# A change to a kernel

A Trainium2 kernel in Tile. Each change is traced through the code before it is run; then its result is given, and at the end why.

## The inputs

From the reference program:

~~~python
D_MODEL = 1024
BATCH = 1
SEQ = 1024
DEPTH = 1
DEC_BATCH = 8
DEC_SEQ = 1
PAST_LEN = 2048
PAGE_SIZE = 128
HEAD_DIM = 64
HEADS_PER_GROUP = 4
DIL_GROUPS = ((128, 1), (512, 4), (2048, 16))
N_ATTN_HEADS = HEADS_PER_GROUP * len(DIL_GROUPS)
QKV_W = N_ATTN_HEADS * HEAD_DIM
ATTN_OUT = HEADS_PER_GROUP * HEAD_DIM
Q_BLOCK = 128
NUM_BUCKETS = 32
MAX_DISTANCE = 2048
D_INNER = 2 * D_MODEL
SSD_HEAD_DIM = 64
SSD_HEADS = D_INNER // SSD_HEAD_DIM
SSD_GROUPS = 8
D_STATE = 128
D_CONV = 4
CONV_DIM = D_INNER + 2 * SSD_GROUPS * D_STATE
SSD_CHUNK = 128
D_FF = 4 * D_MODEL
EPS = 1e-6
N_IN = 3 * QKV_W + D_INNER + CONV_DIM + SSD_HEADS + 2 * D_MODEL
kernel_name = 'hybrid_dilated_attn_ssd_decoder_step'
~~~

The reference program's inputs, by name, type and shape:

~~~text
x_prompt: float32 [1, 1024, 1024]
x_sample: float32 [8, 1, 1024]
cache_kv_g0: float32 [1, 8, 128, 2, 4, 64]
cache_kv_g1: float32 [1, 8, 512, 2, 4, 64]
cache_kv_g2: float32 [1, 8, 2048, 2, 4, 64]
state_ssm: float32 [1, 8, 32, 64, 128]
state_conv: float32 [1, 8, 3, 4096]
c_prompt: float32 [1, 1024]
c_sample: float32 [8, 1024]
rel_bias: float32 [32, 12]
w_ada: float32 [1, 1024, 6144]
b_ada: float32 [1, 6144]
norm1_g: float32 [1, 1024]
norm2_g: float32 [1, 1024]
w_in: float32 [1, 1024, 10528]
conv_w: float32 [1, 4, 4096]
conv_b: float32 [1, 4096]
dt_bias: float32 [1, 32]
a_log: float32 [1, 32]
d_skip: float32 [1, 32]
ssd_norm_g: float32 [1, 2048]
w_o_attn: float32 [1, 256, 1024]
w_o_ssd: float32 [1, 2048, 1024]
w_out: float32 [1, 1024, 1024]
w_up: float32 [1, 1024, 4096]
w_down: float32 [1, 4096, 1024]
final_g: float32 [1024]
~~~

## The kernel

This version passes the check below. Parts that the changes do not touch are left out, as marked.

~~~python
import math
from contextlib import ExitStack
import concourse.bass as bass
import concourse.tile as tile
from concourse import mybir
F32 = mybir.dt.float32
F32R = mybir.dt.float32r
I32 = mybir.dt.int32
AF = mybir.ActivationFunctionType
OP = mybir.AluOpType
AX = mybir.AxisListType
PSUM = bass.MemoryType.PSUM
DRAM = bass.MemoryType.DRAM
D = 1024
S = 1024
NB = 8
NT = S + NB
CH = [(0, 384), (384, 384), (768, 264)]
GROUPS = [(128, 1), (512, 4), (2048, 16)]
EPS = 1e-6
# ... lines 21 to 23 left out
R_BADA, R_N1, R_N2, R_CB, R_SG = 0, 48, 56, 64, 96
def dap(src, offset, ap):
    return bass.AP(tensor=src.tensor, offset=src.offset + offset, ap=ap)
# ... lines 27 to 31 left out
def _trunk(ctx, tc, nc, I, O):
    V, A, P, T = nc.vector, nc.scalar, nc.gpsimd, nc.tensor
    dma = nc.sync.dma_start
    ctx.enter_context(tc.manual_schedule(engines={mybir.EngineType.PE}))
    consts = ctx.enter_context(tc.tile_pool(name="consts", bufs=1))
    dram = ctx.enter_context(tc.tile_pool(name="dram", bufs=1, space=DRAM))
    psum = ctx.enter_context(tc.tile_pool(name="psum", bufs=1, space=PSUM))
    wp = ctx.enter_context(tc.tile_pool(name="wp", bufs=1))
    hp_ = ctx.enter_context(tc.tile_pool(name="hp", bufs=1))
    def ps_mm():
        return psum.tile([128, 512], F32, name="mm", tag="mm", bufs=3)
    def ps_():
        return psum.tile([128, 512], F32, name="ps", tag="ps", bufs=5)
# ... lines 45 to 49 left out
    w_in, w_ada, w_oa, w_os, w_out, w_up, w_dn = (
        I[n].rearrange("o a b -> (o a) b") for n in
        ('w_in', 'w_ada', 'w_o_attn', 'w_o_ssd', 'w_out', 'w_up', 'w_down'))
    lastw = [None]
    raws = [(wp, 3)]
    def load_raw(src, r0, kt, c0, n, pool=None, bufs=None):
        if not pool:
            raws.append(raws.pop(0))
            pool, bufs = raws[-1]
        raw = pool.tile([128, 512], F32, name="wraw", tag="wraw", bufs=bufs)
        raw = raw[:, :kt * n].rearrange("p (a b) -> p a b", a=kt)
        cols = src.shape[1]
        lastw[0] = dma(raw, dap(src, r0 * cols + c0, [[cols, 128], [128 * cols, kt], [1, n]]))
        return raw
    def load_w(src, r0, kt, c0, n, side=False, into=None, raw=None):
        if raw is None:
            raw = load_raw(src, r0, kt, c0, n)
        if into:
            hi, lo = into
        elif side:
            hi = wp.tile([128, 256], F32R, name="shi", tag="shi", bufs=2)
            lo = wp.tile([128, 256], F32R, name="slo", tag="slo", bufs=2)
        else:
            hi = wp.tile([128, 512], F32R, name="whi", tag="whi", bufs=4)
            lo = wp.tile([128, 512], F32R, name="wlo", tag="wlo", bufs=4)
        hi, lo = (x[:, :kt * n].rearrange("p (a b) -> p a b", a=kt) for x in (hi, lo))
        A.copy(hi, raw)
        P.tensor_tensor(lo, raw, hi, op=OP.subtract)
        return hi, lo
    class Dense:
        def __init__(self, src, r0, c0, n, x, evac, pre=None, halo=0):
            self.a = (src, r0, c0, n, x, evac, pre)
            self.halo = halo
            self.units = self.raw = None
# ... lines 84 to 89 left out
        def load(self, into=None, kt=4):
            if self.units is None:
                self.fetch(kt)
                src, r0, c0, n, *_ = self.a
                self.units = [None] * self.nk
                for i, raw in enumerate(self.raw):
                    k = i * self.kt
                    u = min(self.kt, self.nk - k)
                    hi, lo = load_w(src, 0, u, c0, n, into=into[i] if into else None, raw=raw)
                    self.units[k:k + u] = [(hi[:, i, :], lo[:, i, :]) for i in range(u)]
        def steps(self):
            src, r0, c0, n, x, evac, pre = self.a
            if pre:
                pre()
            xh, xl = x if isinstance(x, tuple) else x()
            nk = len(xh)
            for ci, (t0, nt) in enumerate(CH):
                idle = 0
                while gated[0] and live[ci // 2] >= CKB[ci // 2] - 1 and idle < 20:
                    clock[0] += 1
                    idle = 0 if pump(2) else idle + 1
                ps = ps_mm()
                m = nt + (self.halo if ci else 0)
                for k in range(nk):
                    wh, wl = self.units[k]
                    a, b = xh[k][ci], xl[k][ci]
                    T.matmul(ps[:n, :m], wh, a, start=(k == 0), stop=False)
                    T.matmul(ps[:n, :m], wh, b, start=False, stop=False)
                    T.matmul(ps[:n, :m], wl, a, start=False, stop=(k == nk - 1))
                evac(ci, t0, nt, ps)
                yield
    sides = []
    live = [0, 0]
    gated = [0]
    clock = [0]
    def rest(n):
        t = clock[0] + n
        while clock[0] < t:
            yield 'wait'
    def pump(n):
        done = 0
        while n > 0:
            for g in list(sides):
                r = next(g, 'end')
                if r == 'end':
                    sides.remove(g)
                if r != 'wait':
                    break
            else:
                return done
            n -= 1
            done += 1
        return done
    def drain():
        while sides:
            clock[0] += 1
            pump(2)
    nxt = []
    def run(jobs, pace=0.0, after=None, ahead=1):
        credit = 0.0
        jobs = list(jobs)
        for i, job in enumerate(jobs):
            job.load()
            if i + 1 < len(jobs):
                jobs[i + 1].load()
            elif after is not None:
                after.load()
            for j in jobs[i + 2:i + 1 + ahead]:
                j.fetch()
            for _ in job.steps():
                clock[0] += 1
                credit += pace
                k = int(credit)
                credit -= k
                pump(k)
    cst = consts.tile([128, 257], F32, name="cst")
    dma(cst, I['c_masks'])
    ident, tri, ones = cst[:, :128], cst[:, 128:256], cst[:, 256:]
    vecT = consts.tile([128, 112], F32, name="vecT")
# ... lines 169 to 176 stand in the diff
    dcy = consts.tile([128, 8, 32], F32, name="dcy")
# ... lines 178 to 183 stand in the diff
    ac_d = dram.tile([2, 32, 1024], F32, name="ac_d")
    HALO = 4
    hx_ = h_tiles(HALO)
    hh, hl = hx_
    h_ = tuple([[t[:, HALO if ci else 0:] for ci, t in enumerate(r)] for r in x] for x in hx_)
    def rsqrt_cols(y, v, t):
        V.tensor_scalar(y.bitcast(I32), v.bitcast(I32), -0.5, 1597463007.0, op0=OP.mult, op1=OP.add)
        for _ in range(3):
            V.tensor_tensor(t, v, y, op=OP.mult)
# ... lines 193 to 241 stand in the diff
            T.matmul(ps[:, i:i + 1], sq[:, i * 128:(i + 1) * 128], ones, start=True, stop=True)
        r = pool.tile([128, 3, 3], F32, name="rstd", tag="rstd", bufs=2)
# ... lines 244 to 342 stand in the diff
        return ckp.tile([128, (384, 264)[k]], dt, name="ck", tag=f"ck{k}", bufs=CKB[k])
    def abig():
        return at.tile([128, NT], F32, name="big", tag="big", bufs=12)
    def bias_side():
        relb = dp.tile([33, 12], F32, name="relb")
        V.memset(relb, -1e30)
        dma(relb[:32], I['rel_bias'])
        ohs = []
        for g in range(3):
            ohs.append(dp.tile([33, 384], F32, name="oh", tag="oh", bufs=2))
            dma(ohs[g], I['c_onehot'][:, g, :])
        yield from rest(2)
        for g in range(3):
            oh = ohs[g]
            for h in range(4 * g, 4 * g + 4):
                ps = ps_()
                T.matmul(ps[:, :384], relb[:, h:h + 1].to_broadcast([33, 128]), oh, start=True, stop=True)
# ... lines 360 to 365 stand in the diff
        g, t = divmod(u, 2)
        dil = GROUPS[g][1]
# ... lines 368 to 373 stand in the diff
                n = min(S, t0 + nt) - t0
                i0 = t0 // dil
                o = dst[:, :S].rearrange("p (r i) -> p i r", r=dil)[:, i0:i0 + n // dil, :]
                i = ps[:, :n].rearrange("p (i r) -> p i r", r=dil)
                if w == 0:
                    A.mul(o, i, 0.125)
                elif w == 1:
                    A.copy(o, i)
                else:
                    V.tensor_copy(o, i)
                if nt > n:
                    if w == 0:
                        V.tensor_scalar(dst[:, S:], ps[:, n:nt], 0.125, None, op0=OP.mult)
                    else:
                        V.tensor_copy(dst[:, S:], ps[:, n:nt])
                    if w == 2:
                        tiles.append('made')
# ... lines 391 to 399 stand in the diff
        ko = O[f'kv_g{g}_prompt']
        bias = at.tile([128, 2, 256], F32, name="bias", tag="bias", bufs=2)
        h0 = 4 * g + 2 * t
        if g < 2:
            dma(bias, dap(rep_d, h0 * 128 * 384 + 127, [[383, 128], [128 * 384, 2], [1, 256]]))
        else:
            V.memset(bias, -1e30)
            for r in range(2):
                dma(bias[r * 64:(r + 1) * 64, :, r * 64:(r + 1) * 64],
                    dap(rep_d, h0 * 128 * 384 + 255, [[383, 64], [128 * 384, 2], [1, 64]]))
# ... lines 410 to 414 left out
        def tok(j):
            kout = j == 7 if g == 0 else (j % 2 == 1 if g == 1 else True)
            kv = vtok[j] = at.tile([128, 2, 128], F32, name="kv", tag="kv", bufs=5)
            ps = ps_()
            T.transpose(ps[:, 128:256], vt[:, j * 128:(j + 1) * 128], ident)
            if not kout:
                A.copy(kv[:, 1, :], ps[:, 128:256])
                return
            T.transpose(ps[:, 0:128], kt[:, j * 128:(j + 1) * 128], ident)
            A.copy(kv.rearrange("p k c -> p (k c)"), ps[:, :256])
# ... lines 425 to 432 left out
        def scores(j):
            nk = 128 * len(kbs[j])
            b0 = 128 if (g < 2 and nk == 128) else 0
            st = sts[j] = at.tile([128, 2, 256], F32, name="st", tag="st", bufs=4)
# ... lines 437 to 448 left out
            for hb in range(2):
                A.activation(st[:, hb, :nk], st[:, hb, :nk], AF.Exp, bias=nm[:, hb:hb + 1],
                             accum_out=lm[:, hb:hb + 1])
        def turn(j):
            ps = ps_()
            n = len(kbs[j])
            for kb in range(n):
                for hb in range(2):
                    i = 2 * kb + hb
                    T.transpose(ps[:, i * 128:(i + 1) * 128], sts[j][:, hb, kb * 128:(kb + 1) * 128], ident)
            pt = pts[j] = at.tile([128, 4, 128], F32, name="pt", tag="pt", bufs=2)
            (A.copy if j % 2 else V.tensor_copy)(pt.rearrange("p a b -> p (a b)")[:, :256 * n], ps[:, :256 * n])
        def values(j):
            ps = ps_()
# ... lines 463 to 470 left out
            base = u * NT * 132
            if g == 0:
                dma(dap(att_d, base + j * 128 * 132, [[132, 128], [1, 132]]), o)
            elif g == 1:
                dma(dap(att_d, base + ((j // 2) + (j % 2) * 512) * 132, [[4 * 132, 128], [1, 132]]), o)
            else:
                for r in range(2):
                    dma(dap(att_d, base + (2 * j + r) * 132, [[16 * 132, 64], [1, 132]]),
                        o[r * 64:(r + 1) * 64])
        yield from rest(1)
        for j in range(11):
            if j < 8:
                scores(j)
                tok(j)
            if j == 0:
                row = at.tile([8, 3, 128], F32, name="row", tag="row", bufs=1)
                ps = ps_()
                for w in range(3):
                    T.transpose(ps[:8, w * 128:(w + 1) * 128], tiles[w][:, S:], ident)
                V.tensor_copy(row.rearrange("p k c -> p (k c)"), ps[:8, :384])
                dma(dap(qkv_d, g * 8 * 768 + t * 128, [[768, 8], [256, 3], [1, 128]]), row)
                dma(dap(O[f'kv_g{g}_sample'], (off - 1) * 512 + t * 128, [[off * 512, 8], [256, 2], [1, 128]]),
                    row[:, 1:3, :])
                rowed.add(u)
            if 2 <= j < 10:
                turn(j - 2)
# ... lines 497 to 503 stand in the diff
        yield from rest(1)
        win, dil = GROUPS[g]
        off = min(win, 2048)
        cache = I[f'cache_kv_g{g}']
        row = dc.tile([8, 3, 256], F32, name="row", tag="row", bufs=1)
        dma(row.rearrange("p k c -> p (k c)"), qkv_d[g])
        bd = dc.tile([8, 4, 129], F32, name="bd", tag="bd", bufs=1)
        dma(bd, dap(rep_d, g * 4 * 128 * 384 + 127, [[384, 8], [128 * 384, 4], [1, 129]]))
        sc = dc.tile([128, 4, 8], F32, name="sc", tag="sc", bufs=1)
        for b in range(8):
            qb = dc.tile([128, 256], F32, name="qb", tag="qb", bufs=2)
            dma(qb, dap(qkv_d, (g * 8 + b) * 768, [[0, 128], [1, 256]]))
            kc = dc.tile([128, 256], F32, name="kc", tag="kc", bufs=4)
            dma(kc, dap(cache, b * off * 512, [[dil * 512, 128], [1, 256]]))
            P.tensor_tensor(kc, kc, qb, op=OP.mult)
            V.tensor_reduce(sc[:, :, b], kc.rearrange("p (h d) -> p h d", h=4), axis=AX.X, op=OP.add)
            if b % 2:
                yield from rest(1)
        yield from rest(2)
# ... lines 523 to 527 left out
        ps = ps_()
# ... lines 529 to 535 left out
        V.tensor_reduce(mx, sm, axis=AX.X, op=OP.max)
        V.tensor_copy(so_[:, :, 130:132], mx.rearrange("p (t h) -> p t h", t=2))
        V.tensor_scalar(sn[:, 4:8], mx, -1.0, None, op0=OP.mult)
        for h in range(4):
            A.activation(sm[:, h, :], sm[:, h, :], AF.Exp, bias=sn[:, 4 + h:5 + h],
                         accum_out=so_[:, h // 2, 128 + h % 2:129 + h % 2])
        yield from rest(3)
        ps = ps_()
# ... lines 544 to 570 left out
        ps = ps_()
# ... lines 572 to 579 left out
    def dt_side(dp):
        raw = dtraw
# ... lines 582 to 589 left out
        ps = ps_()
# ... lines 591 to 595 left out
        pv = ps[:, :288].rearrange("p (c h) -> p c h", h=32)
# ... lines 597 to 604 left out
        V.tensor_scalar(t, u, 2.0, None, op0=OP.add)
        V.reciprocal(t, t)
        V.tensor_tensor(t, t, u, op=OP.mult)
        V.tensor_tensor(t2, t, t, op=OP.mult)
# ... lines 609 to 611 left out
        V.scalar_tensor_tensor(p, p, 1.0, t, op0=OP.add, op1=OP.mult)
        V.tensor_scalar(x, x, 0.0, None, op0=OP.max)
        V.scalar_tensor_tensor(dtk, p, 2.0, x, op0=OP.mult, op1=OP.add)
# ... lines 615 to 640 left out
        ps = ps_()
# ... lines 642 to 648 left out
        ps = ps_()
# ... lines 650 to 659 left out
    def z_jobs(gi, tl):
        jobs = []
        for t in range(2):
            tl['z'].append([None] * 3)
            def evac(ci, t0, nt, ps, t=t):
                dst = tl['z'][t][ci] = ck(nt, 1)
                th = sa.tile([128, 384], F32, name="th", tag="th", bufs=2)
# ... lines 667 to 671 left out
    def x_jobs(gi, tl):
        chans = [gi * 256, gi * 256 + 128, 2048 + gi * 128, 3072 + gi * 128]
        st = {}
        def fin():
            pt = ps_()
# ... lines 677 to 686 left out
        for i, ch in enumerate(chans):
            f = ch // 128
            tl['x'].append([None] * 3)
            def evac(ci, t0, nt, ps, i=i, f=f):
                n = min(S, t0 + nt) - t0
                w = [cwT[:, k, f:f + 1] for k in range(4)]
                bias = vecT[:, R_CB + f:R_CB + f + 1]
# ... lines 694 to 701 left out
                if nt > n:
                    V.scalar_tensor_tensor(acc[:, n:nt], ps[:, x0 + n:x0 + nt], w[3], cvs[:, f, :],
                                           op0=OP.mult, op1=OP.add)
                    if i == 0:
                        st['last'] = sa.tile([128, 4, 11], F32, name="last", tag="last", bufs=2)
                    A.copy(st['last'][:, i, :], ps[:, x0 + n - 3:x0 + nt])
                th = sa.tile([128, 384], F32, name="th", tag="th", bufs=2)
# ... lines 709 to 715 left out
    def ssd_sides(gi, tl):
# ... lines 717 to 721 left out
        def decode():
            while tl['nx'] < 12:
                yield 'wait'
# ... lines 725 to 727 left out
            rb = sa.tile([11, 256], F32, name="rb", tag="tail", bufs=2)[:8].rearrange("p (k n) -> p k n", k=2)
# ... lines 729 to 734 left out
            def load(bh):
                if bh > 3:
                    return
                bc = sd.tile([128, 2, 2, 128], F32, name="bc", tag="bc", bufs=2)
                dma(bc, dap(bc_d, gi * 2048 + bh * 256, [[0, 128], [1024, 2], [128, 2], [1, 128]]))
                hs_ = []
                for t in range(2):
                    r0 = bh * 2 * 262144 + (4 * gi + 2 * t) * 8192
                    hst = sd.tile([128, 2, 128], F32, name="hst", tag="hst", bufs=3)
                    dma(hst, dap(ws, r0, [[128, 128], [262144, 2], [1, 128]]))
                    hs_.append((r0, hst))
                got[bh] = bc, hs_
# ... lines 747 to 767 left out
        A_, S_ = {}, {}
        D_ = {}
        def load(c):
            if c > 7:
                return
            ar = D_[c] = sd.tile([128, 4, 128], F32, name="ar", tag="ar", bufs=3)
            dma(ar, dap(ac_d, 4 * gi * 1024 + c * 128, [[0, 128], [1024, 4], [1, 128]]))
        def prep(c):
# ... lines 776 to 782 left out
            pt = ps_()
# ... lines 784 to 797 left out
            for h in range(4):
                A.activation(ar[:, h, :], ar[:, h, :], AF.Relu, bias=acs[:, c, 4 * gi + h:4 * gi + h + 1],
                             scale=-1.0)
# ... lines 801 to 803 left out
        def state(c):
# ... lines 805 to 807 left out
            st = S_[c] = sd.tile([128, 256], F32, name="state", tag="state", bufs=3)
# ... lines 809 to 859 left out
        def project():
# ... lines 861 to 866 left out
            for f in range(8):
                fetch(f + 1)
                hi, lo = w[f]
# ... lines 870 to 883 left out
        def chunks():
            while gi and tls[gi - 1]['c'] < 8:
                yield 'wait'
            for c in range(3):
                load(c)
            while tl['nx'] < 12:
                yield 'wait'
# ... lines 891 to 908 left out
            for t in range(2):
                T.transpose(ps[:, t * 128:(t + 1) * 128], S_[7][:, t * 128:(t + 1) * 128], ident)
            fin = sd.tile([128, 2, 128], F32, name="fin", tag="er", bufs=2)
            A.copy(fin, ps[:, :256].rearrange("p (t n) -> p t n", t=2))
            dma(dap(O['ssm_prompt'], 4 * gi * 8192, [[128, 128], [16384, 2], [1, 128]]), fin)
            yield
        def finish_():
            for ci in range(3):
                while tl['c'] < min(8, 3 * ci + 3) or tl['nz'] < 6 or (ci == 2 and not tl['dec']):
                    yield 'wait'
                yield from rest(1)
                sums(ci)
                yield from rest(2)
                rstd(ci)
                yield from rest(2)
# ... lines 924 to 926 left out
        return [finish_(), chunks(), decode()]
    def finish(gens):
        idle = 0
        while any(g in sides for g in gens):
            clock[0] += 1
            idle = 0 if pump(2) else idle + 1
            assert idle < 50
# ... lines 934 to 953 stand in the diff
    finish(ats[:5])
    qk_cm[0].__exit__(None, None, None)
    ck_cm = tc.tile_pool(name="ck", bufs=1)
    ckp = ck_cm.__enter__()
    sa_cm = tc.tile_pool(name="sa", bufs=1)
    sa = sa_cm.__enter__()
    cvs = sa.tile([128, 32, 8], F32, name="cvs")
    def conv_side():
        scv = I['state_conv'].rearrange("l b k c -> (l b k) c")
        cs = []
        for f in range(0, 32, 3):
            n = min(3, 32 - f)
            cs.append(ck())
            dma(cs[-1][:24, :n * 128], scv[:, f * 128:(f + n) * 128])
        yield
        yield from rest(1)
        for f0 in (0, 16):
            ps = ps_()
            for i in range(16):
                f = f0 + i
                T.transpose(ps[:, i * 24:(i + 1) * 24], cs[f // 3][:24, (f % 3) * 128:(f % 3) * 128 + 128],
                            ident[:24, :24])
            pv = ps[:, :384].rearrange("p (i b k) -> p i k b", i=16, k=3)
            fs = slice(f0, f0 + 16)
            c, t = (sa.tile([128, 384], F32, name="th", tag="th", bufs=2)[:, :128]
                    .rearrange("p (i b) -> p i b", i=16) for _ in range(2))
# ... lines 980 to 990 left out
    run(x_jobs(0, tls[0]), after=zj0[0], pace=4)
# ... lines 992 to 1007 left out
    run(main, pace=4.0)
    tas = {}
    def ga_job(f):
        def ev(ci, t0, nt, ps):
            t = tas[f, ci] = ck(nt, 1)
            A.activation(t[:, :nt], ps[:, :nt], AF.Tanh, scale=0.5)
        return Dense(w_in, 0, GA_C + f * 128, 128, h_, ev)
    def gs_job(f):
        def ev(ci, t0, nt, ps):
            t = ck(nt)
            A.activation(t[:, :nt], ps[:, :nt], AF.Tanh, scale=0.5)
            s = sacc[f][:, t0:t0 + nt]
            V.scalar_tensor_tensor(s, t[:, :nt], 1.0, s, op0=OP.add, op1=OP.mult)
        return Dense(w_in, 0, GS_C + f * 128, 128, h_, ev)
    gs = [gs_job(f) for f in range(8)]
    run([ga_job(f) for f in range(8)], pace=4, after=gs[0])
    gated[0] = 0
    drain()
    sd_cm.__exit__(None, None, None)
    sa_cm.__exit__(None, None, None)
    mg_cm = tc.tile_pool(name="mg", bufs=1)
    mg = mg_cm.__enter__()
    A2 = A1
    V.tensor_scalar(A2, mod[:, 32:40, :], 1.0, None, op0=OP.add)
    V.tensor_tensor(A2, A2, vecT[:, R_N2:R_N2 + 8, None].to_broadcast([128, 8, 9]), op=OP.mult)
    V.tensor_scalar(mod[:, 16:24, :], mod[:, 16:24, :], 0.5, None, op0=OP.mult)
    ath = [mg.tile([128, NT], F32R, name=f"ath{t}") for t in range(2)]
    atlo = [mg.tile([128, NT], F32R, name=f"atl{t}") for t in range(2)]
# ... lines 1036 to 1046 stand in the diff
            V.tensor_tensor(mx[:n], m[:n, 0, :, 130:132], m[:n, 1, :, 130:132], op=OP.max)
            V.tensor_tensor(mx[:n], mx[:n], m[:n, 2, :, 130:132], op=OP.max)
            V.tensor_tensor(e[:n], m[:n, :, :, 130:132], mx[:n, None].to_broadcast([n, 3, 2, 2]), op=OP.subtract)
            A.activation(e[:n], e[:n], AF.Exp)
            V.tensor_tensor(w[:n], e[:n], m[:n, :, :, 128:130], op=OP.mult)
            V.tensor_tensor(mx[:n], w[:n, 0], w[:n, 1], op=OP.add)
            V.tensor_tensor(mx[:n], mx[:n], w[:n, 2], op=OP.add)
            V.reciprocal(mx[:n], mx[:n])
            V.tensor_tensor(e[:n], e[:n], mx[:n, None].to_broadcast([n, 3, 2, 2]), op=OP.mult)
            for g in range(3):
                uv = m[:n, g, :, :128].rearrange("p t (h d) -> p t h d", h=2)
                P.tensor_tensor(uv, uv, e[:n, g, :, :, None].to_broadcast([n, 2, 2, 64]), op=OP.mult)
            V.tensor_tensor(m[:n, 0, :, :128], m[:n, 0, :, :128], m[:n, 1, :, :128], op=OP.add)
            V.tensor_tensor(m[:n, 0, :, :128], m[:n, 0, :, :128], m[:n, 2, :, :128], op=OP.add)
        def turn(j):
            n = 128 if j < 8 else 8
            m = ms[j]
            ps = ps_()
            for t in range(2):
                T.transpose(ps[:, t * 128:t * 128 + n], m[:n, 0, t, :128], ident[:n, :n])
            for t in range(2):
# ... lines 1068 to 1078 stand in the diff
            s = sacc[f][:, t0:t0 + nt]
            V.scalar_tensor_tensor(t, t, 1.0, ps[:, :nt], op0=OP.add, op1=OP.mult)
            P.tensor_tensor(s, s, t, op=OP.add)
            A.copy(g_[0][f][ci], s)
            V.tensor_tensor(g_[1][f][ci], s, g_[0][f][ci], op=OP.subtract)
            if ci == 2:
                oa_done.append(f)
        return Dense(w_oa, 0, f * 128, 128, at2, ev)
    def add_gated(x, t0, nt, ps, gate):
        n = min(S, t0 + nt) - t0
        V.scalar_tensor_tensor(x[:, t0:t0 + n], ps[:, :n], gate[:, 0:1], x[:, t0:t0 + n],
                               op0=OP.mult, op1=OP.add)
        if nt > n:
            tm = consts.tile([128, 8], F32, name="gtmp", tag="gtmp", bufs=2)
            V.tensor_tensor(tm, ps[:, n:nt], gate[:, 1:9], op=OP.mult)
            V.tensor_tensor(x[:, S:], x[:, S:], tm, op=OP.add)
    def wo_job(f):
        def ev(ci, t0, nt, ps):
            add_gated(x1[f], t0, nt, ps, mod[:, 16 + f, :])
            sl = slice(t0, t0 + nt)
            if f == 0:
                A.activation(ssq[ci][:, :nt], x1[f][:, sl], AF.Square)
            else:
                sq = ck(nt)
                A.activation(sq[:, :nt], x1[f][:, sl], AF.Square)
                V.tensor_tensor(ssq[ci][:, :nt], ssq[ci][:, :nt], sq[:, :nt], op=OP.add)
# ... lines 1105 to 1141 stand in the diff
    run(gs, pace=3.0)
    finish([mgs])
    g_ = h_tiles()
    x1 = acc_tiles()
    oa_done = []
    wo = [wo_job(f) for f in range(8)]
# ... lines 1148 to 1154 stand in the diff
    wo_n = [0, 0, 0]
    def norm2(ci):
        t0, nt = CH[ci]
        sl = slice(t0, t0 + nt)
        n = min(S, t0 + nt) - t0
        while wo_n[ci] < 8:
            yield 'wait'
        if nt < 384:
            V.memset(ssq[ci][:, nt:], 0.0)
        yield from rest(1)
        r = rstd_cols(ssq[ci], 1.0 / D, EPS, n2)
        yield from rest(1)
        ps = ps_()
        for i in range(3):
            T.transpose(ps[:, i * 128:(i + 1) * 128], r[:, i:i + 1].to_broadcast([128, 128]), ident)
        for f in range(8):
            t = n2.tile([128, 384], F32, name="ht", tag="ht", bufs=3)
            V.tensor_tensor(t[:, :nt], x1[f][:, sl], ps[:, :nt], op=OP.mult)
            A.activation(t[:, :n], t[:, :n], AF.Identity, bias=mod[:, 24 + f, 0:1], scale=A2[:, f, 0:1])
            if nt > n:
                V.tensor_tensor(t[:, n:nt], t[:, n:nt], A2[:, f, 1:9], op=OP.mult)
                V.tensor_tensor(t[:, n:nt], t[:, n:nt], mod[:, 24 + f, 1:9], op=OP.add)
            (A.copy if f % 2 else V.tensor_copy)(uh[f][ci], t[:, :nt])
            (V if f % 2 else P).tensor_tensor(ul[f][ci], t[:, :nt], uh[f][ci], op=OP.subtract)
        yield
    def run_by_chunk(jobs, pace, after=()):
        gens = [j.steps() for j in jobs]
        after = list(after)
        for ci in range(3):
# ... lines 1184 to 1189 left out
    def up_job(f, x, i):
        def ev(ci, t0, nt, ps):
            dh, dl = x[0][i], x[1][i]
            sl = slice(t0, t0 + nt)
# ... lines 1194 to 1212 left out
    while norms[0] in sides:
# ... lines 1214 to 1253 left out
    with tc.tile_pool(name="fn", bufs=1) as fn:
# ... lines 1255 to 1262 left out
        def turn(j, f0, f1, ps=None, c0=0):
            n, sl = out_rows(j)
            if j not in rows:
                rows[j] = fn.tile([128, 1024], F32, name="xo", tag="xo", bufs=3)
            if ps is None:
                ps = ps_()
            for k in range(f0, f1):
                T.transpose(ps[:n, c0 + (k - f0) * 128:c0 + (k - f0 + 1) * 128], x1[k][:, sl], ident)
            def evac(acc):
                w = (f1 - f0) * 128
                A.activation(jk[:n, :w], ps[:n, c0:c0 + w], AF.Square, accum_out=acc[:n])
                V.tensor_tensor(rows[j][:n, f0 * 128:f1 * 128], ps[:n, c0:c0 + w],
                                fgb[:n, f0 * 128:f1 * 128], op=OP.mult)
            return evac
        def put(j, r):
            n, sl = out_rows(j)
# ... lines 1279 to 1284 left out
        def final(ci):
            s2 = fn.tile([128, 6, 3], F32, name="s2", tag="s2", bufs=2)
            V.memset(s2[:, :3], 1.0)
            js = range(3 * ci, 3 * ci + 3)
            for f0, f1 in ((0, 4), (4, 8)) if ci < 2 else ((0, 4), (4, 6), (6, 8)):
                while dn[ci] < f1:
                    yield 'wait'
# ... lines 1292 to 1311 left out
        run(ups[7], after=downs[0])
# ... lines 1313 to 1318 left out
        gens = [d.steps() for d in downs]
        for ci in range(3):
# ... lines 1321 to 1335 left out
    for g, (_, dil) in enumerate(GROUPS):
# ... lines 1337 to 1367 left out
def kernel(**inputs):
# ... lines 1369 to 1374 left out
    I = {n: nc.dram_tensor(n, a.shape, mybir.dt.from_np(a.dtype), kind="ExternalInput").ap()
# ... lines 1376 to 1381 left out
~~~

## The check

Each version is built for the chip and then run in the instruction-level simulator with its race detector on. The run must end, and the outputs must be finite and agree with the reference within bounds. A version can fail by a data race, a semaphore race, a deadlock, NaN or inf, wrong values, a read of memory that it has not written, or a refusal by the build. The simulator fills memory that was never written with NaN and refuses most reads of bytes that still belong to an earlier tile. Tile gives a tile its slot at its first write; tiles of one tag take their slots in the order in which the code first writes them, while other ready work may be reordered; a deadlock over slots is found when the kernel is built.

## Change 1, to the kernel above

~~~diff
--- before.py
+++ after.py
@@ -169,8 +169,6 @@
     cwT = consts.tile([128, 4, 32], F32, name="cwT")
     mod = consts.tile([128, 48, 9], F32, name="mod")
     cT = consts.tile([128, 8, 9], F32, name="cT")
-    chl = consts.tile([128, 8, 18], F32R, name="chl")
-    chz = consts.tile([128, 8, 18], F32R, name="chz")
     A1 = consts.tile([128, 8, 9], F32, name="A1")
     dtk = consts.tile([128, 9, 32], F32, name="dtk")
     acs = consts.tile([128, 8, 32], F32, name="acs")
@@ -178,6 +176,7 @@
     cdk = consts.tile([128, 8, 32], F32, name="cdk")
     dsel = consts.tile([128, 16, 17], F32, name="dsel")
     att_d = dram.tile([3, 2, NT, 132], F32, name="att_d")
+    xT_d = dram.tile([8, 128, NT], F32, name="xT_d")
     rep_d = dram.tile([12, 128, 384], F32, name="rep_d")
     qkv_d = dram.tile([3, 8, 768], F32, name="qkv_d")
     bc_d = dram.tile([8, 2, 8, 128], F32, name="bc_d")
@@ -193,49 +192,41 @@
             V.scalar_tensor_tensor(t, t, -0.5, y, op0=OP.mult, op1=OP.mult)
             V.scalar_tensor_tensor(y, t, 1.5, y, op0=OP.add, op1=OP.mult)
     class Mod:
-        def __init__(self, c, pool, bufs):
-            self.c = c
-            self.pool, self.bufs = pool, bufs
-            self.r, self.w = {}, {}
+        def __init__(self, q, pool, bufs):
+            self.q, self.pool, self.bufs = q, pool, bufs
+            self.r = {}
         def raw(self, k):
             if k < 8:
-                self.r[k] = load_raw(w_ada, 128 * k, 1, 512 * self.c, 512, self.pool, self.bufs[0])
-        def split(self, k):
-            if k < 8:
-                raw = self.r[k][:, 0, :]
-                hi, lo = self.w[k] = [self.pool.tile([128, 512], F32R, name=n, tag=n, bufs=self.bufs[1])
-                                      for n in ("mhi", "mlo")]
-                A.copy(hi, raw)
-                (V if k % 2 else P).tensor_tensor(lo, raw, hi, op=OP.subtract)
+                r = self.r[k] = self.pool.tile([128, 2048], F32, name="wada", tag="wada", bufs=self.bufs)
+                lastw[0] = dma(r, dap(w_ada, 128 * k * 6 * D + 2048 * self.q, [[6 * D, 128], [1, 2048]]))
         def steps(self, slow=False):
-            ahead = self.bufs[1] - 1
-            for k in range(self.bufs[0]):
+            m = self.pool.tile([128, 512], F32, name="m4", tag="m4", bufs=1)
+            P.memset(m, 0.0)
+            for k in range(self.bufs):
                 self.raw(k)
-            for k in range(ahead):
-                self.split(k)
             if slow:
-                yield from rest(1)
+                yield from rest(2)
             ps = ps_() if slow else ps_mm()
             for k in range(8):
-                self.split(k + ahead)
-                self.raw(k + self.bufs[0])
-                hi, lo = self.w[k]
-                T.matmul(ps[:18, :], chl[:, k, :], hi, start=(k == 0), stop=False)
-                T.matmul(ps[:18, :], chz[:, k, :], lo, start=False, stop=(k == 7))
-                if slow:
-                    yield from rest(1)
-            m = self.pool.tile([18, 512], F32, name="m18", tag="m18", bufs=1)
-            V.tensor_copy(m, ps[:18, :])
+                for j in range(4):
+                    T.matmul(ps[32 * j:32 * j + 9, :], cT[:, k, :], self.r[k][:, 512 * j:512 * (j + 1)],
+                             start=(k == 0), stop=(k == 7))
+                self.raw(k + self.bufs)
+                yield from rest(2 if slow else 0)
+            for j in range(4):
+                sl = slice(32 * j, 32 * j + 9)
+                (A.copy if j % 2 else V.tensor_copy)(m[sl], ps[sl])
             if slow:
                 yield from rest(1)
             pt = ps_()
             for i in range(4):
-                T.transpose(pt[:, i * 18:(i + 1) * 18], m[:, i * 128:(i + 1) * 128], ident[:18, :18])
-            pv = pt[:, :72].rearrange("p (f c) -> p f c", c=18)
-            f0 = 4 * self.c
-            V.tensor_tensor(mod[:, f0:f0 + 4, :], pv[:, :, :9],
-                            vecT[:, R_BADA + f0:R_BADA + f0 + 4, None].to_broadcast([128, 4, 9]), op=OP.add)
-            V.tensor_tensor(mod[:, f0:f0 + 4, :], pv[:, :, 9:], mod[:, f0:f0 + 4, :], op=OP.add)
+                T.transpose(pt[:, i * 128:(i + 1) * 128], m[:, i * 128:(i + 1) * 128], ident)
+            f0 = 16 * self.q
+            V.tensor_tensor(mod[:, f0:f0 + 16, :].rearrange("p (j i) c -> p j i c", i=4),
+                            pt.rearrange("p (i j c) -> p j i c", i=4, j=4)[:, :, :, :9],
+                            vecT[:, R_BADA + f0:R_BADA + f0 + 16].rearrange("p (j i) -> p j i", i=4)[:, :, :, None]
+                            .to_broadcast([128, 4, 4, 9]), op=OP.add)
+            yield
     def rstd_cols(sq, scale, eps, pool):
         ps = ps_()
         for i in range(3):
@@ -244,99 +235,107 @@
         V.tensor_scalar(r[:, 1], ps[:, :3], scale, eps, op0=OP.mult, op1=OP.add)
         rsqrt_cols(r[:, 0], r[:, 1], r[:, 2])
         return r[:, 0]
+    qk_cm = [tc.tile_pool(name="qka", bufs=1), tc.tile_pool(name="qkb", bufs=1, side="right")]
+    qk = [qk_cm[0].__enter__(), None]
     dr_cm = tc.tile_pool(name="dr", bufs=1)
     dr = dr_cm.__enter__()
     dtraw = dr.tile([32, NT], F32, name="dtraw")
     def dt_evac(ci, t0, nt, ps):
         V.tensor_copy(dtraw[:, t0:t0 + nt], ps[:32, :nt])
     dj = Dense(w_in, 0, DT_C, 32, h_, dt_evac)
-    with tc.tile_pool(name="p0", bufs=1) as p0:
-        c9 = p0.tile([9, 1024], F32, name="c9")
-        dma(c9[0:1], I['c_prompt'])
-        dma(c9[1:9], I['c_sample'])
-        v1 = p0.tile([112, 128], F32, name="v1")
-        dma(v1[0:48], I['b_ada'].rearrange("o (a b) -> (o a) b", b=128))
-        dma(v1[48:56], I['norm1_g'].rearrange("o (a b) -> (o a) b", b=128))
-        dma(v1[56:64], I['norm2_g'].rearrange("o (a b) -> (o a) b", b=128))
-        dma(v1[64:96], I['conv_b'].rearrange("o (a b) -> (o a) b", b=128))
-        dma(v1[96:112], I['ssd_norm_g'].rearrange("o (a b) -> (o a) b", b=128))
-        v2 = p0.tile([128, 128], F32, name="v2")
-        dma(v2, I['conv_w'].rearrange("o k (a b) -> (o k a) b", b=128))
-        ss = p0.tile([128, 9], F32, name="ss")
-        V.memset(ss, 1.0)
-        xt = []
-        def load_x(j):
-            x = p0.tile([128, 1024], F32, name="xt", tag="xt", bufs=9)
+    p0_cm = tc.tile_pool(name="p0", bufs=1)
+    p0 = p0_cm.__enter__()
+    px_cm = tc.tile_pool(name="px", bufs=1)
+    px = px_cm.__enter__()
+    def xt_tile():
+        return px.tile([128, 1024], F32, name="xt", tag="xt", bufs=5)
+    c9 = xt_tile()[:9]
+    dma(c9[0:1], I['c_prompt'])
+    dma(c9[1:9], I['c_sample'])
+    xt = []
+    def load_x(ci):
+        for j in range(3 * ci, 3 * ci + 3):
+            x = xt_tile()
             if j < 8:
                 dma(x, I['x_prompt'][0, j * 128:(j + 1) * 128, :])
             else:
                 dma(x[:8], I['x_sample'].rearrange("b o d -> (b o) d"))
             xt.append(x)
-        th = p0.tile([9, 1024], F32, name="th")
-        A.activation(th, c9, AF.Tanh, scale=0.5)
-        V.scalar_tensor_tensor(c9, th, 1.0, c9, op0=OP.add, op1=OP.mult)
-        ps = ps_()
+    mod0 = Mod(0, p0, 3).steps()
+    v1 = px.tile([112, 128], F32, name="v1")
+    dma(v1[0:48], I['b_ada'].rearrange("o (a b) -> (o a) b", b=128))
+    dma(v1[48:56], I['norm1_g'].rearrange("o (a b) -> (o a) b", b=128))
+    dma(v1[56:64], I['norm2_g'].rearrange("o (a b) -> (o a) b", b=128))
+    dma(v1[64:96], I['conv_b'].rearrange("o (a b) -> (o a) b", b=128))
+    dma(v1[96:112], I['ssd_norm_g'].rearrange("o (a b) -> (o a) b", b=128))
+    v2 = px.tile([128, 128], F32, name="v2")
+    dma(v2, I['conv_w'].rearrange("o k (a b) -> (o k a) b", b=128))
+    ss = p0.tile([128, 9], F32, name="ss")
+    V.memset(ss, 1.0)
+    rs = p0.tile([128, 2, 9], F32, name="rs")
+    load_x(0)
+    th = xt_tile()[:9]
+    A.activation(th, c9, AF.Tanh, scale=0.5)
+    V.scalar_tensor_tensor(c9, th, 1.0, c9, op0=OP.add, op1=OP.mult)
+    ps = ps_()
+    for k in range(8):
+        T.transpose(ps[:, k * 9:k * 9 + 9], c9[:, k * 128:(k + 1) * 128], ident[:9, :9])
+    A.mul(cT, ps[:, :72].rearrange("p (k c) -> p k c", c=9), 0.5)
+    ps = ps_()
+    T.transpose(ps[:, :112], v1, ident[:112, :112])
+    T.transpose(ps[:, 128:256], v2, ident)
+    V.tensor_copy(vecT, ps[:, :112])
+    A.mul(cwT, ps[:, 128:256].rearrange("p (k f) -> p k f", k=4), 0.5)
+    A.mul(vecT[:, R_CB:R_CB + 32], vecT[:, R_CB:R_CB + 32], 0.5)
+    xn = {}
+    def make_x(ci):
+        js = range(3 * ci, 3 * ci + 3)
+        t0, nt = CH[ci]
+        for j in js:
+            n = 128 if j < 8 else 8
+            junk = px.tile([128, 1024], mybir.dt.bfloat16, name="junk", tag="junk", bufs=1)
+            A.activation(junk[:n], xt[j][:n], AF.Square, accum_out=ss[:n, j:j + 1])
+        c3 = slice(3 * ci, 3 * ci + 3)
+        V.tensor_scalar(ss[:, c3], ss[:, c3], 1.0 / D, EPS, op0=OP.mult, op1=OP.add)
+        rsqrt_cols(rs[:, 0, c3], ss[:, c3], rs[:, 1, c3])
+        st = {}
         for k in range(8):
-            T.transpose(ps[:, k * 9:k * 9 + 9], c9[:, k * 128:(k + 1) * 128], ident[:9, :9])
-        A.mul(cT, ps[:, :72].rearrange("p (k c) -> p k c", c=9), 0.5)
-        zero = p0.tile([128, 144], F32, name="zero")
-        V.memset(zero, 0.0)
-        V.tensor_copy(chz.rearrange("p k c -> p (k c)"), zero[:, :144])
-        V.tensor_copy(chl[:, :, :9], cT)
-        V.tensor_copy(chz[:, :, :9], cT)
-        V.tensor_tensor(chl[:, :, 9:], cT, chl[:, :, :9], op=OP.subtract)
-        ps = ps_()
-        T.transpose(ps[:, :112], v1, ident[:112, :112])
-        T.transpose(ps[:, 128:256], v2, ident)
-        V.tensor_copy(vecT, ps[:, :112])
-        A.mul(cwT, ps[:, 128:256].rearrange("p (k f) -> p k f", k=4), 0.5)
-        A.mul(vecT[:, R_CB:R_CB + 32], vecT[:, R_CB:R_CB + 32], 0.5)
-        mods = [Mod(c, p0, (9, 4)) for c in (2, 3, 0, 1)]
-        for i, m in enumerate(mods):
-            for _ in m.steps():
-                pass
-        for j in range(9):
-            load_x(j)
-        V.tensor_scalar(A1, mod[:, 8:16, :], 1.0, None, op0=OP.add)
-        V.tensor_tensor(A1, A1, vecT[:, R_N1:R_N1 + 8, None].to_broadcast([128, 8, 9]), op=OP.mult)
-        rs = p0.tile([128, 2, 9], F32, name="rs")
-        junk = p0.tile([128, 1024], F32, name="junk")
-        def make_h(ci):
-            js = range(3 * ci, 3 * ci + 3)
-            for j in js:
+            if k % 2 == 0:
+                st[k] = st[k + 1] = px.tile([128, 2, 384], F32, name="xT", tag="xT", bufs=3)
+            ps = ps_()
+            for i, j in enumerate(js):
                 n = 128 if j < 8 else 8
-                A.activation(junk[:n], xt[j][:n], AF.Square, accum_out=ss[:n, j:j + 1])
-            c3 = slice(3 * ci, 3 * ci + 3)
-            V.tensor_scalar(ss[:, c3], ss[:, c3], 1.0 / D, EPS, op0=OP.mult, op1=OP.add)
-            rsqrt_cols(rs[:, 0, c3], ss[:, c3], rs[:, 1, c3])
-            for j in js:
-                n = 128 if j < 8 else 8
-                V.tensor_scalar(xt[j][:n], xt[j][:n], rs[:n, 0, j:j + 1], None, op0=OP.mult)
-            t0, nt = CH[ci]
-            np_ = min(S, t0 + nt) - t0
-            for k in range(8):
-                ps = ps_()
+                T.transpose(ps[:, i * 128:i * 128 + n], xt[j][:n, k * 128:(k + 1) * 128], ident[:n, :n])
+            A.copy(st[k][:, k % 2, :nt], ps[:, :nt])
+            if k == 0:
+                rb = ps_()
                 for i, j in enumerate(js):
-                    n = 128 if j < 8 else 8
-                    T.transpose(ps[:, i * 128:i * 128 + n], xt[j][:n, k * 128:(k + 1) * 128], ident[:n, :n])
-                h = p0.tile([128, 384], F32, name="h", tag="h", bufs=4)
-                A.activation(h[:, :np_], ps[:, :np_], AF.Identity, bias=mod[:, k, 0:1], scale=A1[:, k, 0:1])
-                if nt > np_:
-                    V.tensor_tensor(h[:, np_:nt], ps[:, np_:nt], A1[:, k, 1:9], op=OP.mult)
-                    V.tensor_tensor(h[:, np_:nt], h[:, np_:nt], mod[:, k, 1:9], op=OP.add)
-                V.tensor_copy(h_[0][k][ci], h[:, :nt])
-                (P if k % 2 else V).tensor_tensor(h_[1][k][ci], h[:, :nt], h_[0][k][ci], op=OP.subtract)
-                if ci:
-                    for x, y in zip(hx_, h_):
-                        A.copy(x[k][ci][:, :HALO], y[k][ci - 1][:, CH[ci - 1][1] - HALO:])
-        dj.load()
-        dsteps = dj.steps()
-        for ci in range(3):
-            make_h(ci)
-            next(dsteps)
+                    T.transpose(rb[:, i * 128:(i + 1) * 128], rs[:, 0, j:j + 1].to_broadcast([128, 128]), ident)
+            x = xn[k, ci] = p0.tile([128, nt], F32, name="xn", tag=f"xn{ci}", bufs=8)
+            V.tensor_tensor(x, st[k][:, k % 2, :nt], rb[:, :nt], op=OP.mult)
+            if k % 2:
+                dma(xT_d[k - 1:k + 1, :, t0:t0 + nt].rearrange("k p t -> p k t"), st[k][:, :, :nt])
+    def make_h(ci):
+        t0, nt = CH[ci]
+        n = min(S, t0 + nt) - t0
+        for k in range(8):
+            x = xn[k, ci]
+            V.tensor_scalar(x[:, :n], x[:, :n], A1[:, k, 0:1], mod[:, k, 0:1], op0=OP.mult, op1=OP.add)
+            if nt > n:
+                V.tensor_tensor(x[:, n:nt], x[:, n:nt], A1[:, k, 1:9], op=OP.mult)
+                V.tensor_tensor(x[:, n:nt], x[:, n:nt], mod[:, k, 1:9], op=OP.add)
+            A.copy(h_[0][k][ci], x)
+            V.tensor_tensor(h_[1][k][ci], x, h_[0][k][ci], op=OP.subtract)
+            if ci:
+                for y, z in zip(hx_, h_):
+                    A.copy(y[k][ci][:, :HALO], z[k][ci - 1][:, CH[ci - 1][1] - HALO:])
+    make_x(0)
+    for _ in mod0:
+        pass
+    V.tensor_scalar(A1, mod[:, 8:16, :], 1.0, None, op0=OP.add)
+    V.tensor_tensor(A1, A1, vecT[:, R_N1:R_N1 + 8, None].to_broadcast([128, 8, 9]), op=OP.mult)
+    make_h(0)
     ckp = None
-    at_cm = tc.tile_pool(name="at", bufs=1, side="right")
-    at = at_cm.__enter__()
     def ck(n=384, count=0, dt=F32):
         k = int(n <= 264)
         live[k] += count
@@ -360,6 +359,7 @@
                 st = dp.tile([128, 384], F32, name="rep", tag="oh2", bufs=2)
                 V.tensor_copy(st, ps[:, :384])
                 dma(rep_d[h], st)
+                repped.add(h)
                 if h % 2:
                     yield from rest(1)
     def attn_jobs(u, tiles):
@@ -368,6 +368,9 @@
         jobs = []
         for w, c in enumerate((Q_C, K_C, V_C)):
             def pre():
+                while u > 1 and ats[u - 2] in sides:
+                    clock[0] += 1
+                    pump(2)
                 tiles.append(qk[u % 2].tile([128, NT], F32, name="big", tag="big", bufs=3))
             def evac(ci, t0, nt, ps, w=w):
                 dst = tiles[w]
@@ -391,9 +394,9 @@
             jobs.append(Dense(w_in, 0, c + g * 256 + t * 128, 128, h_, evac, pre=pre))
         return jobs
     def attn_side(u, tiles):
-        while len(tiles) < 4:
+        g, t = divmod(u, 2)
+        while len(tiles) < 4 or 4 * g + 2 * t + 1 not in repped:
             yield 'wait'
-        g, t = divmod(u, 2)
         win, dil = GROUPS[g]
         off = min(win, 2048)
         qt, kt, vt = tiles[:3]
@@ -497,7 +500,7 @@
             if j >= 3:
                 values(j - 3)
             yield from rest(1)
-    rowed = set()
+    rowed, repped = set(), set()
     def decode_attn(g):
         while 2 * g + 1 not in rowed:
             yield 'wait'
@@ -934,20 +937,41 @@
     tls = [dict(z=[], x=[], nz=0, nx=0, c=0, dec=0) for _ in range(8)]
     atl = [[] for _ in range(6)]
     aj = [attn_jobs(u, atl[u]) for u in range(6)]
+    first = [dj] + aj[0]
+    wt = [p0.tile([128, 2048], F32R, name="wada", tag="wada", bufs=3) for _ in range(2)]
+    dj.load(into=[(wt[0][:, i * 256:i * 256 + 128], wt[0][:, i * 256 + 128:i * 256 + 256]) for i in range(2)])
+    aj[0][0].load()
+    load_x(1)
+    aj[0][1].load()
+    aj[0][2].load(into=[(wt[1][:, i * 1024:i * 1024 + 512], wt[1][:, i * 1024 + 512:i * 1024 + 1024])
+                        for i in range(2)])
+    load_x(2)
+    gens = [j.steps() for j in first]
+    make_x(1)
+    for ci in range(3):
+        for i, g in enumerate(gens):
+            next(g)
+            clock[0] += 1
+            if i == 0 and ci < 2:
+                make_h(ci + 1)
+            if i == 1 and ci == 0:
+                make_x(2)
+                px_cm.__exit__(None, None, None)
+    p0_cm.__exit__(None, None, None)
+    at_cm = tc.tile_pool(name="at", bufs=1, side="right")
+    at = at_cm.__enter__()
     dc_cm = tc.tile_pool(name="dc", bufs=1, side="right")
     dc = dc_cm.__enter__()
-    qk_cm = [tc.tile_pool(name="qka", bufs=1, side="right"), tc.tile_pool(name="qkb", bufs=1, side="right")]
-    qk = [None, qk_cm[1].__enter__()]
-    qk[0] = qk_cm[0].__enter__()
+    qk[1] = qk_cm[1].__enter__()
     dp_cm = tc.tile_pool(name="dt", bufs=1)
     dp = dp_cm.__enter__()
     dts = dt_side(dp)
-    mods = (x for c in (4, 5, 8, 9, 6) for x in Mod(c, dp, (2, 2)).steps(True))
+    mods = (x for q in (1, 2) for x in Mod(q, dp, 2).steps(True))
     sides.extend([dts, bias_side(), mods])
     ats = [attn_side(u, atl[u]) for u in range(6)]
     sides.extend(ats)
     sides.append(x for g in range(3) for x in decode_attn(g))
-    run([x for u in range(6) for x in aj[u]], pace=4.0)
+    run([x for u in range(1, 6) for x in aj[u]], pace=4.0)
     finish([dts, mods])
     dp_cm.__exit__(None, None, None)
     dr_cm.__exit__(None, None, None)
@@ -1036,11 +1060,14 @@
     at2 = tuple([chs(t) for t in x] for x in (ath, atlo))
     def merge():
         ms = {}
+        def load(j):
+            n = 128 if j < 8 else 8
+            m = ms[j] = mg.tile([128, 3, 2, 132], F32, name="m", tag="m", bufs=3)
+            dma(m[:n].rearrange("p g t c -> p (g t) c"),
+                dap(att_d, j * 128 * 132, [[132, n], [NT * 132, 6], [1, 132]]))
         def weigh(j):
             n = 128 if j < 8 else 8
-            m = ms[j] = mg.tile([128, 3, 2, 132], F32, name="m", tag="m", bufs=1)
-            dma(m[:n].rearrange("p g t c -> p (g t) c"),
-                dap(att_d, j * 128 * 132, [[132, n], [NT * 132, 6], [1, 132]]))
+            m = ms[j]
             mx = mg.tile([128, 2, 2], F32, name="mx", tag="mx", bufs=2)
             e = mg.tile([128, 3, 2, 2], F32, name="e", tag="e", bufs=2)
             w = mg.tile([128, 3, 2, 2], F32, name="w", tag="w", bufs=2)
@@ -1068,11 +1095,14 @@
                 sl = slice(j * 128, j * 128 + n)
                 A.copy(ath[t][:, sl], ps[:, t * 128:t * 128 + n])
                 V.tensor_tensor(atlo[t][:, sl], ps[:, t * 128:t * 128 + n], ath[t][:, sl], op=OP.subtract)
-        for j in range(9):
-            weigh(j)
-            yield from rest(2)
-            turn(j)
-        yield
+        for j in range(12):
+            if j < 9:
+                load(j)
+            if 1 <= j < 10:
+                weigh(j - 1)
+            if j >= 3:
+                turn(j - 3)
+            yield from rest(1)
     def oa_job(f):
         def ev(ci, t0, nt, ps):
             t = tas[f, ci][:, :nt]
@@ -1105,37 +1135,12 @@
             wo_n[ci] += 1
         return Dense(w_out, 0, f * 128, 128, lambda: g_, ev)
     def xT_side():
-        for part in range(3):
-            js = [8] if part == 2 else range(4 * part, 4 * part + 4)
-            xr = {}
-            for q, (c0, n) in enumerate(((0, 384), (384, 384), (768, 256))):
-                for j in js:
-                    t = xr[j, q] = ck(n)
-                    if j < 8:
-                        dma(t[:, :n], I['x_prompt'][0, j * 128:(j + 1) * 128, c0:c0 + n])
-                    else:
-                        dma(t[:8, :n], I['x_sample'].rearrange("b o d -> (b o) d")[:, c0:c0 + n])
+        for f in range(8):
+            while len(oa_done) <= f:
+                yield 'wait'
+            yield from rest(1)
+            dma(x1[f], xT_d[f])
             yield
-            for f in range(8):
-                while len(oa_done) <= f:
-                    yield 'wait'
-                cols = slice((f % 3) * 128, (f % 3) * 128 + 128)
-                if part < 2 or f == 0:
-                    ps = ps_()
-                if part < 2:
-                    for i, j in enumerate(js):
-                        T.transpose(ps[:, i * 128:(i + 1) * 128], xr[j, f // 3][:, cols], ident)
-                    A.copy(x1[f][:, part * 512:(part + 1) * 512], ps)
-                else:
-                    T.transpose(ps[:, f * 8:f * 8 + 8], xr[8, f // 3][:8, cols], ident[:8, :8])
-                    if f == 7:
-                        for i in range(8):
-                            A.copy(x1[i][:, S:], ps[:, i * 8:i * 8 + 8])
-                if f % 2:
-                    yield
-    md_cm = tc.tile_pool(name="md", bufs=1)
-    md = md_cm.__enter__()
-    sides.append(x for c in (7, 10, 11) for x in Mod(c, md, (2, 2)).steps(True))
     sides.append(merge())
     oa = [oa_job(f) for f in range(8)]
     mgs = list(sides)[-1]
@@ -1148,7 +1153,6 @@
     sides.append(xT_side())
     run(oa, pace=0.7, after=wo[0])
     drain()
-    md_cm.__exit__(None, None, None)
     n2_cm = tc.tile_pool(name="n2", bufs=1, side="right")
     n2 = n2_cm.__enter__()
     ssq = [n2.tile([128, 384], F32, name=f"ssq{i}") for i in range(3)]
~~~

### Trace

1. Hunks in order.
- `chl`, `chz` removed; DRAM tile `xT_d` [8,128,1032] added.
- `Mod` rewritten: tags `wada` [128,2048], `m4`; fp32 matmuls into `ps[32j:32j+9]`; writes `mod[:, 16q:16q+16]`.
- Prologue: pools `qka` (left), `p0`, `px`; tag `xt` bufs 9 to 5, now shared with `c9` and `th`; tags `junk`, `xT`, `xn{ci}`; `make_x`, `make_h`; PSUM `rb`.
- `at` opens later; `repped` added; `pre` waits on `ats[u-2]`; `attn_side` waits on `repped`.
- `first` jobs interleaved by chunk; `wt` in tag `wada`; `Mod` q=1,2 in `dp`; `run` from u=1.
- `merge`: `load` split off, tag `m` stays one tag, bufs 1 to 3; loop of 12.
- `xT_side` becomes `dma(x1[f], xT_d[f])`; pool `md` removed.

2. `Mod` accumulation. Four groups share one bank, at partitions 0, 32, 64, 96, nine each, every one with `start=(k == 0)`. Does j=1's start clear j=0's bits? The Trainium skill, "PSUM — Partial Sum Buffer", states that the clear covers the bank only on the quadrants written, that groups in different quadrants are independent, and that different column tiles may use one bank at once. All four use rows 0 to 127, so one row tile. Each group keeps its sum over k=0..7. Output is 512 fp32, one bank.

3. `Mod` data. `P.memset(m, 0.0)` covers all of `m` in SBUF, a legal target for GpSimd; copies fill rows 32j..32j+8; `ps[sl]` reads only written partitions. After the transposes `pt[p, 128i+32j+c]` is column 2048q+512j+128i+p, feature 16q+4j+i, matching `(j i)` on `mod` and `vecT`. For q=2, k=7 the DMA ends at row 1023, column 6143, inside 6·1024. `raw(k + bufs)` follows the matmuls of k, so the slot it needs is released by earlier code. q=0,1,2 cover `mod[:, 0:48]`, all before `finish([dts, mods])` returns, ahead of the `A2` lines.

4. Tag `xt`, five slots. First writes: `c9`, x0, x1, x2, `th`: five. `load_x(1)` needs three: `th` and `c9` free after the `cT` transposes, x0..x2 after `make_x(0)`. Five tiles free, so x3, x4, x5 and then x6, x7 find slots. x8 needs one of x3..x5, freed by `make_x(1)`, written after `load_x(2)`. Can that close a cycle? `make_x(1)` also issues `xT_d` stores on the sync queue, and tag `xT` has three slots for four tiles: the fourth waits for the store of an earlier one. x3, x4, x5 are each read by the transposes of k=6,7, whose bank is read by `A.copy(st[6]...)`. If the x8 load stood ahead of the stores in a fixed queue, the stores would wait. The transposes of k=6,7 need only a `ps` slot: five slots hold `rb`, k=6, k=7 and two spare once k≤5 are copied. So x3 is released without the fourth `xT` tile, x8 loads, the stores follow. No cycle even in code order.

5. `make_x`. `ss` is preset to 1.0, so column 8 on partitions 8..127 is finite; `rs[:, 0, 8]` is written on all partitions. `rb` column 128i+t holds the rstd of token t of tile j; for ci=2 `rb[:, :264]` lies within 384 written columns and `ps[:, :264]` is 128+128+8 written columns. `xn{ci}` has eight slots for eight tiles. The stores at k=1,3,5,7 cover all eight rows of `xT_d`, chunks 0..383, 384..767, 768..1031, with the unnormalised x that the residual needs. The bf16 `junk` is never read; the Trainium skill, "ScalarE activation tables: per-element evaluation and per-set limits", states that the accumulator adds the fp32 results, so `ss` keeps its precision.

6. Interleave. Trip ci=0: i=0 runs `dj` chunk 0 on `h_` from `make_h(0)`, then `make_h(1)`; i=1 runs q chunk 0, then `make_x(2)`. Trip ci=1: `dj` chunk 1, then `make_h(2)`, which finds `xn[k, 2]`. Trip ci=2 reads chunk 2. Halo copies read chunk ci-1, already made. `pre` appends q, k, v at ci=0 in order w=0,1,2, three tiles for three `big` slots; `made` is appended at ci=2.

7. Weight slots. `wt` takes two of three `wada` slots after the last `Mod` matmuls; both shapes are 8 KiB per partition. `dj` with n=32, four k-tiles: 128 columns each for hi and lo, two units, 512 of 2048. `aj[0][2]`: 512 each, 2048 total. `aj[0][0]` and `aj[0][1]` take two `whi` each, four of four, released at ci=2 before `aj[1]` loads. ScalarE and GpSimd write `wt` before any matmul reads it. `fetch` is left out.

8. SBUF in the prologue, KiB per partition: `p0` 24+2+8·(1.5+1.5+1.03)≈58.5; `px` 20+1+2+9=32; `qka` 12.1; `dr` 4; `wp` 6+16+4=26; `consts` about 12. Sum about 145, plus `hp`, whose lines are left out; `hx_` alone is 16·about 4.1=65 KiB, which would give 210 against about 208. Step 8's `wp` term includes `shi`/`slo` at 4 KiB and `consts` is estimated with left-out tiles; printed `consts` tiles add to 1028+448+512+1728+288+288+1152+3·1024+1088+64=9668 bytes, 9.4 KiB, giving about 207.7. `h_tiles` is left out, so the total cannot be formed exactly; it is near the limit and stays open.

9. Side gating. `repped.add(h)` follows `dma(rep_d[h], st)`; unit u needs heads 4g+2t and 4g+2t+1 and now waits for the second, so the write is traced before the `bias` read. `decode_attn(g)` waits on `rowed`, reached only after head 4g+3. `pre` for u>1 pumps until `ats[u-2]` ends, so `qk[u % 2]` slots are released by earlier code. Left-side pools close in stack order: `px`, `p0`, `dt`, `dr`, `qka`.

10. `merge`, three `m` slots. j=0,1,2 load m0..m2. j=3: `load(3)` is written before `turn(0)`, and needs the slot that `turn(0)` releases. Is that a deadlock? `turn(0)` needs `weigh(0)`, done at j=1, a `ps` slot and `ident`, on TensorE, ScalarE and VectorE; none depends on m3. `weigh(2)` between them reads m2 only. The load waits alone on the sync queue, whose order is not pinned, so a weight DMA behind it can go ahead; and `gs` matmuls written before `turn(0)` have their weights fetched before `load(3)`, because no step of `run` falls between the two calls. The same holds at j=5 (m5 for m2) and j=8 (m8 for m5). j=9..11 turn 6, 7, 8. Every tile is weighed two trips before its turn.

11. `xT_side`. `dma(x1[f], xT_d[f])` is traced after `oa_done` holds f and writes all 1032 columns; `drain()` completes it before `wo_job` reads `x1[f]`. Tile orders it after the stores of step 5.

12. Weighing. No printed line gives a certain fault. The open items are the prologue space of step 8 and the late slot releases of steps 4 and 10, all of which would show at build. The riskiest new access is `load(3)` into tag `m`, closed by `turn(j - 3)` depending on nothing from that load. The forecast is a pass, with a space refusal as the next most likely result.

Verdict before the run: it passes the check (chance of passing: 66 in 100).

### Result

The version deadlocked.

~~~text
DeadlockException: Deadlock detected!
Tile m4_2233 (needed by I-2234, InstMemset from kernel.py::204) is waiting for a slot of tag 'm4' (without tag= or offset=, a tile's tag is its name) of pool 'dt' (bufs=1); all of that tag's slots are held by m4_1117.
Tile bd_3033 (needed by I-3034, InstDMACopy from kernel.py::514) is waiting for a slot of tag 'bd' (without tag= or offset=, a tile's tag is its name) of pool 'dc' (bufs=1); all of that tag's slots are held by bd_1758.
Tile whi_2148 (needed by I-2150, InstTensorCopy from kernel.py::76) is waiting for a slot of tag 'whi' (without tag= or offset=, a tile's tag is its name) of pool 'wp' (bufs=4); all of that tag's slots are held by whi_1423, whi_1427, whi_1640, whi_1644.
Tile wraw_2289 (needed by I-2290, InstDMACopy from kernel.py::62) is waiting for a slot of tag 'wraw' (without tag= or offset=, a tile's tag is its name) of pool 'wp' (bufs=3); all of that tag's slots are held by wraw_2144, wraw_2146, wraw_2287.
Tile bias_2952 (needed by I-2953, InstDMACopy from kernel.py::407) is waiting for a slot of tag 'bias' (without tag= or offset=, a tile's tag is its name) of pool 'at' (bufs=2); all of that tag's slots are held by bias_1634, bias_2408.
Tile kv_1799 (needed by I-1802, InstTensorCopy from kernel.py::424) is waiting for a slot of tag 'kv' (without tag= or offset=, a tile's tag is its name) of pool 'at' (bufs=5); all of that tag's slots are held by kv_1616, kv_1660, kv_1690, kv_1720, kv_1752.
Tile o_1788 (needed by I-1794, InstCustomDveAnt from kernel.py::449) is waiting for a slot of tag 'o' (without tag= or offset=, a tile's tag is its name) of pool 'at' (bufs=4); all of that tag's slots are held by o_1649, o_1679, o_1709, o_1741.
Tile ps_1833 (needed by I-1834, InstMatmult from kernel.py::469) is waiting for a slot of tag 'ps' (without tag= or offset=, a tile's tag is its name) of pool 'psum' (bufs=5); all of that tag's slots are held by ps_1186, ps_1790, ps_1791, ps_1800, ps_1826.
[cut]
~~~

## Trying a fix

No trace step found this. The cut message shows values' matmul I-1834 wanting a `ps` slot. From the printed code, the likely owners follow. Unit 0, started early, is in trip 9; unit 1 has traced trip 2. `ps_1790`, `ps_1791` are unit 1's scores, waiting for `o_1788`; `ps_1800` waits for `kv_1799`; `ps_1826` is unit 0's `turn(7)`, waiting for `pt`; `ps_1186` is the long `Mod` sum. `o_1649` and `kv_1616` are released only by unit 0's `values(6)`, which is `ps_1833`: a cycle. `m4`, `bd`, `whi`, `wraw` and `bias` follow from it. Running `aj[0]` ahead, with the `repped` wait, lets unit 1's projections finish while unit 0 still scores. A repair can bound the overlap of units. A gate on trip 8 does so for all of `o`, `kv`, `pt` and `ps`; more slots would cost space.

~~~diff
--- before.py
+++ after.py
@@ -396,5 +396,5 @@
     def attn_side(u, tiles):
         g, t = divmod(u, 2)
-        while len(tiles) < 4 or 4 * g + 2 * t + 1 not in repped:
+        while len(tiles) < 4 or 4 * g + 2 * t + 1 not in repped or (u and u - 1 not in tailed):
             yield 'wait'
         win, dil = GROUPS[g]
@@ -500,6 +500,8 @@
             if j >= 3:
                 values(j - 3)
+            if j == 8:
+                tailed.add(u)
             yield from rest(1)
-    rowed, repped = set(), set()
+    rowed, repped, tailed = set(), set(), set()
     def decode_attn(g):
         while 2 * g + 1 not in rowed:
~~~

A unit now begins after its predecessor's `values(5)`, when only `o` 6 and 7 and `kv` 5 to 7 live; the older unit stands first in `sides`. Four `o`, five `kv` and two `pt` slots then each find an earlier release, whether or not `Mod` keeps a bank. `pre` still pumps to an end. Risks: unit 5 may reach further into `x_jobs`, and the full scheduling may reveal a hidden slot or space fault in the prologue or in `merge`. A pass is somewhat likelier than not. Chance of passing: 64 in 100.

The patched version passed the check.

The pass confirms that bounding the overlap of neighbouring units removes the cycle. It does not confirm the owners that the try gave to the waiting tiles, which rest partly on left-out lines. The patch cures the fault for the check; the patched version was not run on a chip. It gives up part of the overlap between units and keeps the rest of change 1. No other printed place needed mending for this check.

## Why change 1 failed

A tile waits until a holder of its tag is released. Generators that share tags deadlock when that release itself waits, directly or through other slots, for the tile that needs the slot; live tiles beyond `bufs` make this possible but not certain. Before the change, unit 1 started nine steps after unit 0, once unit 0's trip 8 was past, and only that spacing protected the tags of pool `at`. The cycle lies in the code's own dependencies, and the build stops on it.

On a chip. The build stops while the instructions are being ordered, so no program exists and nothing reaches a chip.

The trace in hindsight. Step 9 checked `repped`, `rowed` and "`qk[u % 2]` slots are released by earlier code". It never checked whether consecutive `attn_side` generators keep their old spacing, and no step counted the tags of pool `at`.

The printed code shows the shift. `run([x for u in range(1, 6) ...` starts unit 1's nine steps immediately, while unit 0 first waits for `bias_side` and then for its own `rest(1)`. `pre` gates only on `ats[u - 2]`, never on u-1. With `tag="kv", bufs=5` and `values(j - 3)`, the slots are full when unit 1 makes its third `tok` call before unit 0's `values(6)`. The lines that make and size `o` are left out, so only the message shows that tag.

Step 12's "No printed line gives a certain fault" overlooked this overlap, and its naming of `load(3)` as the riskiest new access and its forecast of a pass were wrong. Its open items, the space of step 8 and the late releases of steps 4 and 10, stand unchanged in the patched version and did not fail the check.

To carry over. When a change moves the start of one of several interleaved generators that share pool tags, count clock ticks to see which trips now overlap. Add up the live tiles per tag, PSUM included, at the overlap and compare with `bufs`. Where the sum is larger, check whether the use that frees a slot can run without the waiting tile.
